# A change to a kernel

A Trainium2 kernel in raw Bass. Each change is traced through the code before it is run; then its result is given, and at the end why.

## The inputs

From the reference program:

~~~python
D_MODEL = 1024
BATCH = 1
SEQ = 512
DEPTH = 1
HEAD_DIM = 64
DSA_HEADS = 8
DIFF_HEADS = 4
DIFF_DIM = 64
IDX_HEADS = 8
IDX_DIM = 64
TOPK_MAX = 256
D_FF = 4 * D_MODEL
ROPE_THETA = 10000.0
EPS = 1e-6
Q_BLOCK = 128
NEG = -1e30
DSA_W = DSA_HEADS * HEAD_DIM
DIFF_W = DIFF_HEADS * 2 * DIFF_DIM
MIX_W = DSA_W + DIFF_W
IN_SIZES = (DSA_W, DSA_W, DSA_W,
            IDX_HEADS * IDX_DIM, IDX_DIM, IDX_HEADS,
            DIFF_W, DIFF_W, DIFF_W)
IN_COLS = int(sum(IN_SIZES))
SPLIT_POINTS = tuple(int(v) for v in np.cumsum(IN_SIZES)[:-1])
f32 = jnp.float32
N_HEADS_ATTN = 8
N_KV_HEADS = 2
HEAD_DIM_ATTN = 64
ATTN_GROUP = N_HEADS_ATTN // N_KV_HEADS
WINDOW = 128
ATTN_BLOCK = WINDOW
N_REL_BUCKETS = 32
REL_MAX_DISTANCE = 128
N_HEADS_MLSTM = 4
HEAD_DIM_MLSTM = 128
MLSTM_CHUNK = 64
CONV_WIDTH = 5
ATTN_Q_W = N_HEADS_ATTN * HEAD_DIM_ATTN
ATTN_KV_W = N_KV_HEADS * HEAD_DIM_ATTN
MLSTM_W = N_HEADS_MLSTM * HEAD_DIM_MLSTM
MLSTM_GATE_W = 2 * 2 * N_HEADS_MLSTM
def setup_inputs(seed=0):
    out = dict(first_inputs(seed))
    for name, value in second_inputs(seed + 1).items():
        if name != "x":
            out[name + "_2"] = value
    return out
def setup_inputs(seed=0):
    import zlib
    import numpy as np
    out = dict(_drawn_inputs(seed))
    spreads = {}
    factors = {'g_post_mix': 2.721,
     'g_pre_mlp': 2.857,
     'g_post_mlp': 2.903,
     'lambda_q1': 8.0,
     'norm1_g_2': 8.0,
     'attn_q_gain_2': 8.0,
     'attn_k_gain_2': 8.0,
     'attn_sink_2': 8.0,
     'rel_bias_table_2': 2.926,
     'mlstm_conv_b_2': 64.0,
     'mlstm_out_gain_2': 8.0,
     'merge_b_2': 8.0,
     'norm2_g_2': 4.714,
     'b_router_group_2': 5.27,
     'b_router_expert_2': 7.163}
    for name, (base, spread) in spreads.items():
        noise = np.random.default_rng([zlib.crc32(name.encode()), seed]).standard_normal(out[name].shape)
        drawn = base * np.exp(spread * noise) if base else spread * noise
        out[name] = __import__('jax').numpy.asarray(drawn.astype(out[name].dtype))
    for name, factor in factors.items():
        out[name] = (out[name] * factor).astype(out[name].dtype)
    return out
~~~

## The kernel

This version passes the check below. Parts that the changes do not touch are left out, as marked.

~~~python
import math
from contextlib import ExitStack
import numpy as np
import concourse.bass as bass
from concourse import mybir
F32 = mybir.dt.float32
I32 = mybir.dt.int32
ALU = mybir.AluOpType
ACT = mybir.ActivationFunctionType
AX = mybir.AxisListType
P = 128
D = 1024
SEQ = 512
NT = SEQ // P
KT = D // P
HD = 64
D_FF = 4 * D
FT = D_FF // P
# ... lines 19 to 37 left out
def build(nc, io, out):
    ctx = ExitStack()
    with ctx:
        def sb(name, shape, dt=F32):
            return ctx.enter_context(nc.sbuf_tensor(name, shape, dt))
        def sem(name):
            return ctx.enter_context(nc.semaphore(name))
        ps = ctx.enter_context(nc.psum_tensor("ps", [P, 8, 512], F32))
# ... lines 46 to 50 left out
        hT = sb("hT", [P, KT, SEQ])
        mix = sb("mix", [P, NT, D])
        yT = sb("yT", [P, KT, SEQ])
        cbuf = sb("cbuf", [P, 8 * 516])
        stage = sb("stage", [P, 2, D])
        smb = sb("smb", [P, 4, 512])
        ptb = sb("ptb", [P, 2, 512])
# ... lines 58 to 72 left out
        ssy, stdy, rsty = col(8), col(8), col(8)
# ... lines 74 to 79 left out
        wi_rows = smb[64:72, 0, :]
        lam_in = cbuf[:, 0:4 * HD].rearrange("p (n d) -> p n d", n=4)
# ... lines 82 to 85 left out
        qaT = R[:, 6656:8704].rearrange("p (c t) -> p c t", c=4)
        kaT = R[:, 8704:10752].rearrange("p (c t) -> p c t", c=4)
# ... lines 88 to 93 stand in the diff
        qkT = R[:, 0:4096].rearrange("p (c t) -> p c t", c=8)
        vext = R[:, 4096:6160].rearrange("p (i h e) -> p i h e", i=NT, h=4)
# ... lines 96 to 102 left out
        convin = cbuf[:, :].rearrange("p (c t) -> p c t", c=8)
        merged = cbuf[:, 0:4096].rearrange("p (c t) -> p c t", c=8)
# ... lines 105 to 193 left out
        C_UP = len(chunks)
        C_DOWN = C_UP + 8
# ... lines 196 to 198 left out
        C_MERGE = C_P2 + len(chunks2)
        C_WO2 = C_MERGE + 6
        def ring_view(c, k, n):
            return ring[c % 2][:, 0:k * n].rearrange("p (k n) -> p k n", k=k)
        def gates_view(c):
            return ring_view(c, KT, 272)[:, :, 256:272]
        def kv_view(c):
            return ring_view(c, KT, 272)[:, :, 0:256]
# ... lines 207 to 209 left out
        small_load = sem("small_load")
        gb_load = sem("gb_load")
# ... lines 212 to 218 stand in the diff
        turn_src, turn_done, turn_evac = sem("turn_src"), sem("turn_done"), sem("turn_evac")
        proj_done = sem("proj_done")
# ... lines 221 to 225 left out
        exp_done, diff_done = sem("exp_done"), sem("diff_done")
        probT_done, pt_ready, pv_done = sem("probT_done"), sem("pt_ready"), sem("pv_done")
# ... lines 228 to 234 stand in the diff
        vext_done, va2_done, sig_done = sem("vext_done"), sem("va2_done"), sem("sig_done")
        sq_done, ssb_done, hstd_done, qkn_done, kdup_done = (
# ... lines 237 to 264 left out
        ov = {n: sem(f"over_{n}") for n in ("wg", "wu", "wd", "id", "gather", "store", "free")}
        y_gather = [[sem(f"y_gather{c}_{i}") for i in range(NT)] for c in range(2)]
# ... lines 267 to 274 left out
        for chunk, dst in ((5, qaT), (6, kaT)):
# ... lines 276 to 281 left out
        C_GATES = b + 4
# ... lines 283 to 311 left out
        for n in range(NT):
            lo, hi = max(0, n - 1), min(NT, n + 2)
# ... lines 314 to 334 left out
        chunk_done = {}
        for g, it_ in enumerate(G1 + G2):
# ... lines 337 to 351 stand in the diff
        @block.sync
        def _(sp):
            for i in range(NT):
                sp.dma_start(x[:, i, :], io["x"][0, i * P:(i + 1) * P, :]).then_inc(x_load[i], 16)
            def load(c, src):
                if c >= 2:
                    sp.wait_ge(*chunk_done[c - 2])
                k, n = src.shape[1], src.shape[2]
                dst = kv_view(c) if c == C_GATES else ring_view(c, k, n)
                sp.dma_start(dst, src).then_inc(ring_load[c % 2], 16)
            def up_cols(at):
                return io["w_up"][0][:, at].rearrange("(k p) c -> p k c", p=P)
            row = 0
            for name, pattern in VECS:
                src = io[name][0].rearrange(pattern, p=P)
                sp.dma_start(vec_rows[row:row + src.shape[0], :], src).then_inc(gain_load, 16)
# ... lines 368 to 374 left out
            def small_in(dst, src):
                smalls.append(dst)
                sp.dma_start(dst, src, allow_slow_non_contiguous=True).then_inc(small_load, 16)
# ... lines 378 to 387 left out
            small_in(br[:, 0:NG], bcast(io["b_router_group_2"][0]))
            small_in(br[:, NG:NG + NE], bcast(io["b_router_expert_2"][0]))
# ... lines 390 to 402 stand in the diff
                     .rearrange("(k p) c -> p k c", p=P))
            for n, src in enumerate(chunks2):
                load(C_P2 + n, src)
                if C_P2 + n == C_GATES:
                    sp.dma_start(gates_view(C_GATES), cols_of(w2, GM, 16)).then_inc(gates_load, 16)
            for half in range(2):
                c = C_MERGE + 3 * half
                load(c, cols_of(w2, MG + 512 * half, 512))
                load(c + 1, cols_of(w2, MG + D + 512 * half, 512))
                c += 2
                sp.wait_ge(*chunk_done[c - 2])
                for j, (name, sm) in enumerate((("w_branch_attn_2", ring_load[c % 2]), ("w_branch_mlstm_2", branch_load))):
                    sp.dma_start(ring[c % 2][:, j * 2048:(j + 1) * 2048].rearrange("p (k n) -> p k n", k=4),
# ... lines 416 to 424 left out
            sp.wait_ge(turn_evac, 40)
            for j in range(3):
                sp.dma_start(views[0][j], source[j][0]).then_inc(loads[j][0], 16)
            slot_free = {c % 2: chunk_done[c] for c in (C_WO2, C_WO2 + 1)}
            first = C_WO2 % 2
            for j in (2, first, 1 - first):
                sp.wait_ge(*(slot_free[j] if j < 2 else (u_done, 8)))
                if j == 1 - first:
                    sp.wait_ge(turn_evac, 48)
                sp.dma_start(views[1][j], source[j][1]).then_inc(loads[j][1], 16)
            with sp.Fori(0, NE // 2 - 1) as it:
                for s in range(2):
                    e = it * 2 + (2 + s)
                    for j, used in enumerate((ex["gub"], ex["gub"], ex["downb"])):
                        sp.wait_ge(used, it * 2 + (s + 1))
                        sp.dma_start(views[s][j], source[j][e]).then_inc(loads[j][s], 16)
            sp.wait_ge(job_ready, 1)
            sp.wait_ge(ex["downb"], NE)
            n = sp.value_load(njobs[0:1, 0:1], min_val=0, max_val=MAXJOBS)
            with sp.If(n > 0):
                with sp.Fori(0, n) as j:
                    which = sp.value_load(jobs[0:1, bass.ds(j, 1)], min_val=0, max_val=NE - 1)
                    sp.wait_ge(ov["free"], j + 1)
                    for q, nm_ in enumerate(("wg", "wu", "wd")):
                        sp.dma_start(views[0][q], source[q][which]).then_inc(ov[nm_], 16)
# ... lines 450 to 454 left out
        def _(pool):
            step = [0]
            def then(ins):
                step[0] += 1
                ins.then_inc(zero_ready, 1)
                pool.wait_ge(zero_ready, step[0])
# ... lines 461 to 538 left out
        def _(pe):
            free_when = {}
            def take(*banks):
                for b in banks:
                    if b in free_when:
                        pe.wait_ge(*free_when.pop(b))
# ... lines 545 to 548 left out
            def turn(n, tiles=range(NT)):
                for i in tiles:
                    src = (mix if n in (T_MIX, T_BR) else None)
                    if n in NORM:
                        pe.wait_ge(turn_src, 4 * NORM[n] + i + 1)
                    elif n == T_MIX:
                        pe.wait_ge(o_evac, 2 * i + 2)
                    else:
                        pe.wait_ge(o_evac, 2 * NT + i + 1)
                        pe.wait_ge(mnorm_done, i + 1)
                    for half in range(2):
                        b = turn_bank(n, i, half)
                        take(b)
                        for k in range(4):
                            f = (4 * half + k) * P
                            t = src[:, i, f:f + P] if src is not None else stage[:, i % 2, f:f + P]
                            ins = pe.transpose(ps[:, b, k * P:(k + 1) * P], t, ident[:, :])
                        ins.then_inc(turn_done, 1)
                        turns[0] += 1
                        free_when[b] = (turn_evac, turns[0])
            chunk_seen = [-1]
            def use_chunk(c):
                if c != chunk_seen[0]:
                    pe.wait_ge(ring_load[c % 2], 16 * (c // 2 + 1))
                    chunk_seen[0] = c
# ... lines 574 to 582 left out
            for g, (kind, c, j, _) in enumerate(G1):
                bank = 4 + g % 4
                use_chunk(c)
                if kind in ("rope", "ki"):
# ... lines 587 to 589 left out
                    wv = ring_view(c, KT, 512 if kind == "rope" else 72)
# ... lines 591 to 593 left out
                elif kind == "val":
                    vals += 1
                    group(bank, val_done, vals)
                    wv = ring_view(c, KT, 512)
# ... lines 598 to 657 left out
            def token_out(c0, nchunk, lhs, when, n, evacs=None):
                for half in range(2):
                    for q in range(nchunk):
                        c = c0 + half * nchunk + q
                        use_chunk(c)
                        for i in range(NT):
                            bank = 2 * i + half
                            if evacs and half == 0 and q == 0:
                                if i == 1:
                                    turn(T_MIX, [3])
                                pe.wait_ge(turn_evac, evacs + 2 * (i + 1))
                            if q == 0:
                                take(bank)
                            for k in range(8):
                                ins = pe.matmul(ps[:, bank, :], lhs(8 * q + k, i), ring_view(c, KT, 512)[:, k, :],
                                                start=(q == 0 and k == 0), stop=(q == nchunk - 1 and k == 7))
                            if q == nchunk - 1:
                                ydone[0] += 1
                                ins.then_inc(y_done, 1)
# ... lines 677 to 716 stand in the diff
                q, = pending
                pending.clear()
# ... lines 719 to 723 left out
            def gate_rows_out():
                pe.wait_ge(gate_rows, 1)
                for q in range(2):
                    take(q)
# ... lines 728 to 740 left out
            for g, (kind, c, j) in enumerate(G2):
# ... lines 742 to 744 left out
                if kind in ("conv", "qnorm", "knorm", "om"):
# ... lines 746 to 754 left out
                    wv = kv_view(c) if kind == "knorm" else ring_view(c, KT, 512)
# ... lines 756 to 758 left out
                elif kind == "vm":
# ... lines 760 to 763 left out
                    pe.wait_ge(turn_evac, 24 + 2 * (j + 1))
# ... lines 765 to 844 left out
            bo = 0
# ... lines 846 to 967 left out
            pe.sem_inc(ov["free"], 1)
            with pe.If(n > 0):
                with pe.Fori(0, n) as j:
# ... lines 971 to 988 left out
                    pe.sem_inc(ov["free"], 1)
        @block.scalar
        def _(act):
            steps = [0]
            def then(ins):
                steps[0] += 1
                ins.then_inc(ac, 1)
                act.wait_ge(ac, steps[0])
            def sumsq(i, src, out_col, done, n_done):
                act.activation(ptb[:, :, :], src, ACT.Square, accum_out=out_col).then_inc(done, 1)
                act.wait_ge(done, n_done)
            def norm(n, i):
# ... lines 1001 to 1003 left out
                else:
                    act.wait_ge(x_ready, {T_MLP: 0, T_N1: 4, T_N2: 12}[n] + i + 1)
                sumsq(i, x[:, i, :].rearrange("p (a b) -> p a b", a=2), ss[:, q:q + 1], sumsq_done, q + 1)
                act.activation(std[:, q:q + 1], ss[:, q:q + 1], ACT.Sqrt, bias=epsc[:, 0:1], scale=1.0 / D
# ... lines 1008 to 1015 stand in the diff
                for a in range(NT + 1):
                    if a < NT:
                        y_norm(e, a)
                    if a >= 1:
                        norm(n, a - 1)
# ... lines 1021 to 1027 left out
            for g, (kind, _, _, dst) in enumerate(G1):
                bank = 4 + g % 4
                if kind in ("rope", "ki"):
# ... lines 1031 to 1040 left out
                    if kind == "ki":
                        act.wait_ge(rope_done, swaps)
                        act.activation(kiT[64:128, :], kiT[0:64, :], ACT.Copy).then_inc(ki_dup, 1)
                elif kind == "val":
                    act.wait_ge(proj_done, g + 1)
                    act.activation(dst, ps[:, bank, :], ACT.Copy).then_inc(val_done, 1)
# ... lines 1047 to 1053 left out
            def attention(us):
# ... lines 1055 to 1065 left out
                def take_turned(un):
# ... lines 1067 to 1070 left out
                    act.activation(ptb[:, u % 2, 0:un["w"]], ps[:, 4 + u % 2, 0:un["w"]], ACT.Copy).then_inc(pt_ready, 1)
                for a in range(len(us) + 6):
# ... lines 1073 to 1076 left out
                    for lag, part in ((4, 0), (5, 1)):
                        if 0 <= a - lag < len(us):
                            un = units[us[a - lag]]
                            if not (un["kind"] == "diff" and un["last"]):
                                continue
                            i = un["tile"]
                            if part == 0:
# ... lines 1084 to 1088 left out
                            else:
                                act.wait_ge(o_ss, i + 1)
                                act.activation(hstd[:, 4 * i:4 * i + 4], hss[:, 4 * i:4 * i + 4], ACT.Sqrt,
# ... lines 1092 to 1105 stand in the diff
                act.activation(qkT[:, c, :], qkT[:, c, :], ACT.Silu, bias=convb[:, c:c + 1]).then_inc(qk_ready, 1)
            def head_std(q):
# ... lines 1108 to 1112 left out
            for g, (kind, _, c) in enumerate(G2):
# ... lines 1114 to 1117 left out
                if kind == "conv":
                    act.activation(convin[:, convs, 2:514], src, ACT.Copy).then_inc(conv_in, 1)
# ... lines 1120 to 1134 left out
                elif kind == "va2":
                    act.wait_ge(gates_raw, c + 1)
                    act.activation(va2[:, 2 * c:2 * c + 2, :], src[:, 0:288].rearrange("p (t n) -> p t n", t=2)[:, :, 0:P],
                                   ACT.Copy).then_inc(va2_done, 1)
# ... lines 1139 to 1147 left out
                    act.activation(kdup[64:128, 0, :], kdup[0:64, 0, :], ACT.Copy).then_inc(kdup_done, 1)
                    act.activation(kdup[0:64, 1, :], kdup[64:128, 1, :], ACT.Copy).then_inc(kdup_done, 1)
# ... lines 1150 to 1157 left out
            for r in range(8):
# ... lines 1159 to 1162 left out
                for j in range(NT):
# ... lines 1164 to 1166 left out
                    lo, hi = ((j + 1) * P, 512) if dr == 0 else (0, j * P)
# ... lines 1168 to 1241 left out
        def _(dve):
            steps = [0]
            def then(ins):
                steps[0] += 1
                ins.then_inc(dv, 1)
                dve.wait_ge(dv, steps[0])
# ... lines 1248 to 1250 left out
            def take_turned(n, i):
                for half in range(2):
# ... lines 1253 to 1256 left out
                    dst = (yT if n == T_BR else hT)[:, 4 * half:4 * half + 4, i * P:(i + 1) * P]
                    if n == T_N2 or (n == T_BR and half == 0):
                        dve.tensor_copy(dst, src).then_inc(turn_evac, 1)
                    elif n == T_BR:
                        then(dve.tensor_tensor(dst, src, bc(gcol[:, 4, 4:8], P), ALU.mult))
                        dve.tensor_tensor(dst, dst, sigT[:, :, i * P:(i + 1) * P], ALU.mult).then_inc(turn_evac, 1)
                    else:
                        gi = {T_PRE: 0, T_MIX: 1, T_MLP: 2, T_N1: 3}[n]
                        dve.tensor_tensor(dst, src, bc(gcol[:, gi, 4 * half:4 * half + 4], P), ALU.mult
                                          ).then_inc(turn_evac, 1)
# ... lines 1267 to 1288 left out
            def add_normed(e, n, i):
                q = 4 * e + i
                dve.wait_ge(ystd, q + 1)
                then(dve.reciprocal(rsty[:, q:q + 1], stdy[:, q:q + 1]))
# ... lines 1293 to 1299 stand in the diff
            dve.wait_ge(const_ready, 1)
            then(dve.memset(epsc[:, :], EPS))
            dve.wait_ge(vecs_done, 1)
            for dst, at, n in ((gcol[:, 0, :], 0, 8), (gcol[:, 2, :], 8, 8), (gcol[:, 3, :], 16, 8), (gcol[:, 4, 4:8], 24, 4),
                               (gcol[:, 5, 0:1], 28, 1), (convb[:, :], 29, 8), (mergeb[:, :], 37, 16)):
                dve.tensor_copy(dst, ps[:, 7, at:at + n])
# ... lines 1306 to 1314 left out
            dve.sem_inc(lam_dot, 1)
# ... lines 1316 to 1330 left out
            for g, (kind, _, _, dst) in enumerate(G1):
                bank = 4 + g % 4
                if kind in ("rope", "ki"):
# ... lines 1334 to 1341 left out
                    dve.tensor_tensor(d_, d_, sw, ALU.add).then_inc(rope_done, 1)
# ... lines 1343 to 1369 left out
            def attention(us):
# ... lines 1371 to 1387 left out
                def difference(un):
# ... lines 1389 to 1395 left out
                    dve.scalar_tensor_tensor(out=a_, in0=b_, scalar=den[:, dc + 1:dc + 2], in1=a_,
                                             op0=ALU.mult, op1=ALU.add).then_inc(diff_done, 1)
# ... lines 1398 to 1408 left out
                def diff_squares(un):
                    i = un["tile"]
                    dve.wait_ge(o_sq, i + 1)
                    dve.tensor_reduce(hss[:, 4 * i:4 * i + 4], stage[:, 0, 0:512].rearrange("p (h e) -> p h e", h=4),
                                      AX.X, ALU.add).then_inc(o_ss, 1)
# ... lines 1414 to 1420 left out
                for a in range(len(us) + 7):
# ... lines 1422 to 1425 left out
                    for lag, kinds, part in ((4, ("topk", "window"), outputs), (5, ("diff",), diff_squares),
                                             (6, ("diff",), diff_outputs)):
                        if 0 <= a - lag < len(us) and units[us[a - lag]]["last"] and units[us[a - lag]]["kind"] in kinds:
                            part(units[us[a - lag]])
# ... lines 1430 to 1432 left out
            def epilog(e, n):
                dve.wait_ge(gb_load, 16 * (e + 1))
                for a in range(NT + 2):
                    if a < NT:
                        add_normed(e, n, a)
                    if 0 <= a - 1 < NT:
# ... lines 1439 to 1451 stand in the diff
                dve.memset(convin[:, :, a:a + 2], 0.0)
# ... lines 1453 to 1455 left out
            dve.tensor_tensor(bline, ps[0:8, 0, :], wmask, ALU.add).then_inc(bline_ready, 1)
# ... lines 1457 to 1471 left out
            for g, (kind, _, c) in enumerate(G2):
                g += len(G1)
                bank = bank2(g)
                if kind == "va2":
                    dve.wait_ge(proj_done, g + 1)
                    gbb = gateb[:, :].unsqueeze(1).broadcast_to([P, 2, 16])
                    dve.tensor_tensor(G[:, 2 * c:2 * c + 2, :], ps[:, bank, 0:288].rearrange("p (t n) -> p t n", t=2)[:, :, P:144],
                                      gbb, ALU.add).then_inc(gates_raw, 1)
# ... lines 1480 to 1493 left out
                elif kind == "conv":
                    dve.wait_ge(conv_in, convs + 1)
                    acc = qkT[:, convs, :]
# ... lines 1497 to 1540 left out
            def weigh(r):
                for j in range(NT):
                    dve.wait_ge(qk_done, 4 * (r // 2) + j + 1)
                    lo, hi = (j * P, 512) if r % 2 == 0 else (0, (j + 1) * P)
                    if j == 0:
                        dve.wait_ge(wexp_done, 7 * (r + 1))
                    dve.scalar_tensor_tensor(out=E[:, r % 2, j, lo:hi], in0=ps[:, j, lo:hi], scalar=DM ** -0.5,
                                             in1=E[:, r % 2, j, lo:hi], op0=ALU.mult, op1=ALU.mult).then_inc(sw_done, 1)
            def head_sum(r):
# ... lines 1550 to 1558 left out
                for b_ in range(2):
                    dst = mix[:, 2 * b_:2 * b_ + 2, at]
                    tmp = stage[:, 0, b_ * 256:(b_ + 1) * 256].rearrange("p (c e) -> p c e", c=2)
# ... lines 1562 to 1579 left out
            for a in range(NT + 1):
                if a < NT:
                    dve.wait_ge(msq_done, a + 1)
                    at = 16 + 4 * a
                    dve.tensor_reduce(hss[:, at:at + 4], stage[:, a % 2, 0:512].rearrange("p (h e) -> p h e", h=4),
                                      AX.X, ALU.add).then_inc(mss_done, 1)
                if a >= 1:
# ... lines 1587 to 1590 left out
                    mv = mix[:, i, 512:1024].rearrange("p (h e) -> p h e", h=4)
                    dve.tensor_tensor(mv, mv, bc(hrs[:, at:at + 4], DM), ALU.mult).then_inc(mnorm_done, 1)
            dve.wait_ge(sig_done, 4)
            for i in range(NT):
                take_turned(T_BR, i)
# ... lines 1596 to 1609 stand in the diff
                add_half(0, i)
# ... lines 1611 to 1619 left out
            then(dve.tensor_scalar(r_place, iot[:, 0:8], -64.0, None, ALU.add))
# ... lines 1621 to 1634 left out
            dve.tensor_tensor(r_gd, gl, bc(r_gm, NG), ALU.subtract).then_inc(r_exp, 1)
# ... lines 1636 to 1641 left out
            dve.tensor_tensor(r_dv, r_v2, r_v1, ALU.subtract).then_inc(r_exp, 1)
# ... lines 1643 to 1647 left out
            dve.tensor_tensor(msel[:, 2, :, :], msel[:, 0, :, :], msel[:, 1, :, :], ALU.add).then_inc(sel_ready, 1)
# ... lines 1649 to 1793 left out
~~~

## The check

Each version is built for the chip and then run in the instruction-level simulator with its race detector on. The run must end, and the outputs must be finite and agree with the reference within bounds. A version can fail by a data race, a semaphore race, a deadlock, NaN or inf, wrong values, a read of memory that it has not written, or a refusal by the build. The simulator fills memory that was never written with NaN and refuses most reads of bytes that still belong to an earlier tile.

## Change 1, to the kernel above

~~~diff
--- before.py
+++ after.py
@@ -88,6 +88,10 @@
         vd = R[:, 10752:12800].rearrange("p (i c) -> p i c", i=NT)
         va = R[:, 12800:14848].rearrange("p (i c) -> p i c", i=NT)
         uT = R[:, 0:FT * 512].rearrange("p (f t) -> p f t", f=FT)
+        w_sum = cbuf[:, 0:4096].rearrange("p (s k c) -> p s k c", s=4, k=4)
+        h_sum = yT[:, :, :].rearrange("p (s a) (h t) -> p s (a h) t", s=4, h=2)
+        u_sum = mix[:, :, :].rearrange("p s (k t) -> p s k t", k=4)
+        y_mlp = yT[:, :, :].rearrange("p (i a) b -> p i a b", a=2)
         idx_s = cbuf[:, 0:1536].rearrange("p (i t) -> p i t", i=3)
         dmask = cbuf[:, 1536:3072].rearrange("p (i t) -> p i t", i=3)
         rbuf = cbuf[:, 3072:4096].rearrange("p (s t) -> p s t", s=2)
@@ -212,7 +216,9 @@
         gain_load, vecs_done, vecs_taken = sem("gain_load"), sem("vecs_done"), sem("vecs_taken")
         ring_load = [sem(f"ring_load{s}") for s in range(2)]
         branch_load, gates_load = sem("branch_load"), sem("gates_load")
-        down_used = sem("down_used")
+        up_prod, up_kept, up_read, u_out = sem("up_prod"), sem("up_kept"), sem("up_read"), sem("u_out")
+        w_sums, t_sums = sem("w_sums"), sem("t_sums")
+        down_prod, down_kept, down_read = sem("down_prod"), sem("down_kept"), sem("down_read")
         dv = sem("dv")
         ac = sem("ac")
         sumsq_done, std_done = sem("sumsq_done"), sem("std_done")
@@ -228,7 +234,6 @@
         o_sq, o_ss, o_std, o_evac = sem("o_sq"), sem("o_ss"), sem("o_std"), sem("o_evac")
         y_done, x_ready = sem("y_done"), sem("x_ready")
         ysumsq, ystd = sem("ysumsq"), sem("ystd")
-        up_done, up_relu, up_free = sem("up_done"), sem("up_relu"), sem("up_free")
         gates_raw, gate_abs, gate_rows = sem("gates_raw"), sem("gate_abs"), sem("gate_rows")
         conv_in, conv_done, qk_ready = sem("conv_in"), sem("conv_done"), sem("qk_ready")
         vone_done = sem("vone_done")
@@ -337,15 +342,25 @@
             chunk_done[it_[1]] = (proj_done, g + 1)
         for half in range(2):
             chunk_done[C_WO + half] = (y_done, 4 * (half + 1))
-            for q in range(4):
-                chunk_done[C_DOWN + 4 * half + q] = ((down_used, 3 * half + q + 1) if q < 3 else
-                                                     (y_done, 8 + 4 * (half + 1)))
             for br_ in range(2):
                 chunk_done[C_MERGE + 3 * half + br_] = (proj_done, len(G1) + len(G2) + 8 * half + 4 * (br_ + 1))
-            chunk_done[C_MERGE + 3 * half + 2] = (y_done, 16 + 4 * (half + 1))
-            chunk_done[C_WO2 + half] = (y_done, 24 + 4 * (half + 1))
+            chunk_done[C_MERGE + 3 * half + 2] = (y_done, 8 + 4 * (half + 1))
+            chunk_done[C_WO2 + half] = (y_done, 16 + 4 * (half + 1))
         for q in range(8):
-            chunk_done[C_UP + q] = (up_done, 4 * (q + 1))
+            chunk_done[C_UP + q] = (up_prod, 7 * (q + 1))
+            chunk_done[C_DOWN + q] = (down_prod, 7 * (q + 1))
+        PRODUCTS = ("P1", "P2", "P5", "P6", "P3", "P7", "P4")
+        READ_BY = dict(P2=1, P6=2, P3=4, P7=5, P5=6, P4=7)
+        def up_bank(c, name):
+            return (4 + 7 * c + PRODUCTS.index(name)) % 8
+        def up_bank_free(c, name):
+            p = PRODUCTS.index(name)
+            if p == 0:
+                return up_read, 7 * (c - 1)
+            if p == 1:
+                return up_kept, c
+            return up_read, 7 * (c - 1) + READ_BY[PRODUCTS[p - 1]]
+        DOWN_BANK = dict(P1=4, P2=5, P5=6, P6=7, P3=0, P7=1, P4=2)
         T_PRE, T_MIX, T_MLP, T_N1, T_BR, T_N2 = range(6)
         NORM = {T_PRE: 0, T_MLP: 1, T_N1: 2, T_N2: 3}
         block = ctx.enter_context(nc.Block())
@@ -390,13 +405,8 @@
             assert len(smalls) == N_SMALL, len(smalls)
             for c in range(2, C_UP):
                 load(c, chunks[c])
-            for n in range(2):
+            for n in range(8):
                 load(C_UP + n, up_cols(slice(n * 512, (n + 1) * 512)))
-            with sp.Fori(0, 3) as it:
-                for s in range(2):
-                    sp.wait_ge(up_done, it * 8 + 4 * (s + 1))
-                    sp.dma_start(ring_view(s, KT, 512), up_cols(bass.ds(it * 1024 + (2 + s) * 512, 512))
-                                 ).then_inc(ring_load[s], 16)
             for n in range(8):
                 half, q = n // 4, n % 4
                 load(C_DOWN + n, io["w_down"][0][q * 1024:(q + 1) * 1024, half * 512:(half + 1) * 512]
@@ -677,40 +687,82 @@
                                 free_when[bank] = when(i, half)
                                 if half == 1 and i >= 2:
                                     turn(n, [i - 2])
-                            elif i == NT - 1:
-                                ins.then_inc(down_used, 1)
             token_out(C_WO, 1, lambda k, i: hT[:, k, i * P:(i + 1) * P], lambda i, half: (x_ready, i + 1), T_MLP, evacs=8)
-            use_chunk(C_UP)
-            pe.wait_ge(turn_evac, 20)
-            for part in range(2):
-                if part == 1:
-                    pe.wait_ge(turn_evac, 24)
-                for j in range(4):
-                    if part == 0:
-                        take(4 + j)
-                    for k in range(KT):
-                        ins = pe.matmul(ps[:, 4 + j, 256 * part:256 * part + 256],
-                                        ring_view(C_UP, KT, 512)[:, k, j * P:(j + 1) * P],
-                                        hT[:, k, 256 * part:256 * part + 256], start=(k == 0), stop=(k == KT - 1))
-                    if part == 0 and j in (0, 2):
-                        turn(T_MLP, [2 + j // 2])
-                    if part == 1:
-                        ins.then_inc(up_done, 1)
-            def up_chunk(s, load, free):
-                pe.wait_ge(ring_load[s], load)
-                for j in range(4):
-                    f = 4 * s + j
-                    pe.wait_ge(up_free, free + (f + 1))
-                    for k in range(KT):
-                        ins = pe.matmul(ps[:, 4 + f % 4, :], ring_view(s, KT, 512)[:, k, j * P:(j + 1) * P],
-                                        hT[:, k, :], start=(k == 0), stop=(k == KT - 1))
-                    ins.then_inc(up_done, 1)
-            up_chunk(1, 16 * ((C_UP + 1) // 2 + 1), 0)
-            with pe.Fori(1, 4) as it:
-                for s in range(2):
-                    up_chunk(s, it * 16 + 16 * ((C_UP + s) // 2 + 1), it * 8)
-            pe.wait_ge(up_free, FT + 4)
-            token_out(C_DOWN, 4, lambda k, i: uT[:, k, i * P:(i + 1) * P], lambda i, half: (x_ready, 4 + i + 1), T_N1)
+            def up_chunk(c):
+                wv = ring_view(C_UP + c, KT, 512)
+                def product(name, lhs, rhs, between=()):
+                    bank = up_bank(c, name)
+                    if bank in free_when:
+                        take(bank)
+                    else:
+                        pe.wait_ge(*up_bank_free(c, name))
+                    for j in range(2):
+                        for k in range(4):
+                            ins = pe.matmul(ps[:, bank, 256 * j:256 * j + 256], lhs[:, k, j * P:(j + 1) * P], rhs[:, k, :],
+                                            start=(j == 0 and k == 0), stop=(j == 1 and k == 3))
+                        if len(between) > j:
+                            turn(T_MLP, [between[j]])
+                    ins.then_inc(up_prod, 1)
+                use_chunk(C_UP + c)
+                if c == 0:
+                    pe.wait_ge(turn_evac, 20)
+                product("P1", wv[:, 0:4, 0:256], hT[:, 0:4, 0:256], (2, 3) if c == 0 else ())
+                product("P2", wv[:, 4:8, 0:256], hT[:, 4:8, 0:256])
+                pe.wait_ge(w_sums, 4 * c + 1)
+                pe.wait_ge(t_sums, 1)
+                product("P5", w_sum[:, 0], h_sum[:, 0])
+                pe.wait_ge(w_sums, 4 * c + 2)
+                pe.wait_ge(t_sums, 2)
+                product("P6", w_sum[:, 1], h_sum[:, 1])
+                pe.wait_ge(w_sums, 4 * c + 3)
+                product("P3", w_sum[:, 3], hT[:, 4:8, 256:512])
+                pe.wait_ge(w_sums, 4 * c + 4)
+                pe.wait_ge(t_sums, 3)
+                product("P7", w_sum[:, 2], h_sum[:, 2])
+                pe.wait_ge(t_sums, 4)
+                product("P4", wv[:, 4:8, 256:512], h_sum[:, 3])
+            for c in range(8):
+                up_chunk(c)
+            def down_chunk(n):
+                half, q = n // 4, n % 4
+                wv = ring_view(C_DOWN + n, KT, 512)
+                lo, hi = slice(8 * q, 8 * q + 4), slice(8 * q + 4, 8 * q + 8)
+                def product(name, lhs, rhs):
+                    bank = DOWN_BANK[name]
+                    if n == 0:
+                        pe.wait_ge(*up_bank_free(8, name))
+                    elif n == 4:
+                        pe.wait_ge(*((down_kept, 1) if name == "P1" else (down_read, READ_BY[name])))
+                    for t in range(2):
+                        for k in range(4):
+                            ins = pe.matmul(ps[:, bank, 256 * t:256 * t + 256], lhs[:, k, t * P:(t + 1) * P], rhs[:, k, :],
+                                            start=(q == 0 and t == 0 and k == 0),
+                                            stop=(q == 3 and t == 1 and k == 3))
+                    ins.then_inc(down_prod, 1)
+                use_chunk(C_DOWN + n)
+                if half == 0:
+                    pe.wait_ge(u_out, 8 * (q + 1))
+                product("P1", uT[:, lo, 0:256], wv[:, 0:4, 0:256])
+                product("P2", uT[:, hi, 0:256], wv[:, 4:8, 0:256])
+                pe.wait_ge(w_sums, 32 + 4 * n + 1)
+                pe.wait_ge(t_sums, 4 + 4 * n + 1)
+                product("P5", u_sum[:, 0], w_sum[:, 0])
+                pe.wait_ge(w_sums, 32 + 4 * n + 2)
+                pe.wait_ge(t_sums, 4 + 4 * n + 2)
+                product("P6", u_sum[:, 1], w_sum[:, 1])
+                pe.wait_ge(t_sums, 4 + 4 * n + 3)
+                product("P3", u_sum[:, 3], wv[:, 4:8, 256:512])
+                pe.wait_ge(w_sums, 32 + 4 * n + 3)
+                pe.wait_ge(t_sums, 4 + 4 * n + 4)
+                product("P7", u_sum[:, 2], w_sum[:, 2])
+                pe.wait_ge(w_sums, 32 + 4 * n + 4)
+                product("P4", uT[:, hi, 256:512], w_sum[:, 3])
+            for n in range(8):
+                down_chunk(n)
+            for name in PRODUCTS:
+                free_when[DOWN_BANK[name]] = (down_kept, 2) if name == "P1" else (down_read, 7 + READ_BY[name])
+            free_when[3] = (up_read, 56)
+            turn(T_N1, [0, 1])
             count = dict(conv=0, vm=0, qn=0, om=0)
             pending = []
             def norm_sums():
@@ -1008,8 +1060,12 @@
                                ).then_inc(std_done, 1)
             def y_norm(e, i):
                 q = 4 * e + i
-                act.wait_ge(y_done, 8 * e + 4 + i + 1)
-                sumsq(i, ps[:, 2 * i:2 * i + 2, :], ssy[:, q:q + 1], ysumsq, q + 1)
+                if e == 0:
+                    act.wait_ge(y_done, 4 + i + 1)
+                    sumsq(i, ps[:, 2 * i:2 * i + 2, :], ssy[:, q:q + 1], ysumsq, q + 1)
+                else:
+                    act.wait_ge(down_read, 11 if i < 2 else 14)
+                    sumsq(i, y_mlp[:, i], ssy[:, q:q + 1], ysumsq, q + 1)
                 act.activation(stdy[:, q:q + 1], ssy[:, q:q + 1], ACT.Sqrt, bias=epsc[:, 0:1], scale=1.0 / D
                                ).then_inc(ystd, 1)
             def y_norm_then(e, n):
@@ -1092,14 +1148,21 @@
                                                bias=epsc[:, 0:1], scale=1.0 / P).then_inc(o_std, 1)
             attention(ALL1)
             y_norm_then(0, T_MLP)
-            with act.Fori(0, 4) as it:
-                for f in range(8):
-                    act.wait_ge(up_done, it * 8 + (f + 1))
-                    act.activation(smb[:, f % 4, :], ps[:, 4 + f % 4, :], ACT.Relu).then_inc(up_relu, 1)
-            act.wait_ge(up_free, FT + 4)
+            def keep(dst, bank, after, n, done):
+                act.wait_ge(after, n)
+                act.activation(dst, ps[:, bank, :], ACT.Copy).then_inc(done, 1)
+            for c in range(8):
+                if c:
+                    act.wait_ge(up_read, 7 * (c - 1) + 2)
+                keep(smb[:, 0, :], up_bank(c, "P1"), up_prod, 7 * c + 1, up_kept)
+            act.wait_ge(up_read, 51)
+            for half in range(2):
+                if half:
+                    act.wait_ge(down_read, 2)
+                keep(smb[:, 0, :], DOWN_BANK["P1"], down_prod, 28 * half + 22, down_kept)
+            y_norm_then(1, T_N1)
             act.dma_start(onehot, io["bucket_onehot"]).then_inc(onehot_load, 16)
             act.dma_start(wmask, io["window_mask"]).then_inc(onehot_load, 16)
-            y_norm_then(1, T_N1)
             convs = qn = 0
             def silu(c):
                 act.wait_ge(conv_done, c + 1)
@@ -1293,7 +1356,8 @@
                 if i >= 2:
                     dve.wait_ge(turn_done, 8 * n + 2 * (i - 2) + 2)
                 st = stage[:, i % 2, :]
-                then(dve.scalar_tensor_tensor(out=st.rearrange("p (a b) -> p a b", a=2), in0=ps[:, 2 * i:2 * i + 2, :],
+                then(dve.scalar_tensor_tensor(out=st.rearrange("p (a b) -> p a b", a=2),
+                                              in0=ps[:, 2 * i:2 * i + 2, :] if e == 0 else y_mlp[:, i],
                                               scalar=rsty[:, q:q + 1], in1=gb[:, :].rearrange("p (a b) -> p a b", a=2),
                                               op0=ALU.mult, op1=ALU.mult))
                 dve.tensor_tensor(x[:, i, :], x[:, i, :], st, ALU.add).then_inc(x_ready, 1)
@@ -1439,13 +1503,146 @@
                         norm_stage(n, a - 1)
                     if 0 <= a - 2:
                         take_turned(n, a - 2)
+            def wide(v):
+                return v.rearrange("p (a b) -> p a b", a=2)
+            def weight_sums_up(c):
+                wv = ring_view(C_UP + c, KT, 512)
+                a11, a12, a21, a22 = (wv[:, 4 * k:4 * k + 4, 256 * n:256 * n + 256] for n in range(2) for k in range(2))
+                dve.wait_ge(ring_load[(C_UP + c) % 2], 16 * ((C_UP + c) // 2 + 1))
+                used = 7 * (c - 1)
+                if c:
+                    dve.wait_ge(up_prod, used + 3)
+                dve.tensor_tensor(w_sum[:, 0], a21, a22, ALU.add).then_inc(w_sums, 1)
+                yield
+                if c:
+                    dve.wait_ge(up_prod, used + 4)
+                dve.wait_ge(w_sums, 4 * c + 1)
+                dve.tensor_tensor(w_sum[:, 1], w_sum[:, 0], a11, ALU.subtract).then_inc(w_sums, 1)
+                yield
+                if c:
+                    dve.wait_ge(up_prod, used + 5)
+                dve.wait_ge(w_sums, 4 * c + 2)
+                dve.tensor_tensor(w_sum[:, 3], a12, w_sum[:, 1], ALU.subtract).then_inc(w_sums, 1)
+                yield
+                if c:
+                    dve.wait_ge(up_prod, used + 6)
+                dve.tensor_tensor(w_sum[:, 2], a11, a21, ALU.subtract).then_inc(w_sums, 1)
+                yield
+            def sums_down(n):
+                half, q = n // 4, n % 4
+                wv = ring_view(C_DOWN + n, KT, 512)
+                b11, b12, b21, b22 = (wv[:, 4 * k:4 * k + 4, 256 * c:256 * c + 256] for k in range(2) for c in range(2))
+                a11, a12, a21, a22 = (uT[:, 8 * q + 4 * k:8 * q + 4 * k + 4, 256 * t:256 * t + 256]
+                                      for t in range(2) for k in range(2))
+                prod, used = (down_prod, 7 * (n - 1)) if n else (up_prod, 49)
+                w0, t0 = 32 + 4 * n, 4 + 4 * n
+                dve.wait_ge(ring_load[(C_DOWN + n) % 2], 16 * ((C_DOWN + n) // 2 + 1))
+                dve.wait_ge(prod, used + 3)
+                dve.tensor_tensor(w_sum[:, 0], b12, b11, ALU.subtract).then_inc(w_sums, 1)
+                dve.wait_ge(u_out, 8 * (q + 1))
+                dve.tensor_tensor(u_sum[:, 0], a21, a22, ALU.add).then_inc(t_sums, 1)
+                yield
+                dve.wait_ge(prod, used + 4)
+                dve.wait_ge(w_sums, w0 + 1)
+                dve.tensor_tensor(w_sum[:, 1], b22, w_sum[:, 0], ALU.subtract).then_inc(w_sums, 1)
+                dve.wait_ge(t_sums, t0 + 1)
+                dve.tensor_tensor(u_sum[:, 1], u_sum[:, 0], a11, ALU.subtract).then_inc(t_sums, 1)
+                yield
+                dve.wait_ge(prod, used + 5)
+                dve.wait_ge(t_sums, t0 + 2)
+                dve.tensor_tensor(u_sum[:, 3], a12, u_sum[:, 1], ALU.subtract).then_inc(t_sums, 1)
+                yield
+                dve.wait_ge(prod, used + 6)
+                dve.tensor_tensor(w_sum[:, 2], b22, b12, ALU.subtract).then_inc(w_sums, 1)
+                dve.tensor_tensor(u_sum[:, 2], a11, a21, ALU.subtract).then_inc(t_sums, 1)
+                yield
+                dve.wait_ge(prod, used + 7)
+                dve.wait_ge(w_sums, w0 + 2)
+                dve.tensor_tensor(w_sum[:, 3], w_sum[:, 1], b21, ALU.subtract).then_inc(w_sums, 1)
+                yield
+            for _ in weight_sums_up(0):
+                pass
             epilog(0, T_MLP)
-            dve.sem_inc(up_free, 4)
-            with dve.Fori(0, 4) as it:
-                for f in range(8):
-                    dve.wait_ge(up_relu, it * 8 + (f + 1))
-                    dve.tensor_tensor(uT[:, bass.ds(it * 8 + f, 1), :], smb[:, f % 4:f % 4 + 1, :],
-                                      smb[:, f % 4:f % 4 + 1, :], ALU.mult).then_inc(up_free, 1)
+            b11, b12, b21, b22 = (hT[:, 4 * k:4 * k + 4, 256 * t:256 * t + 256] for k in range(2) for t in range(2))
+            dve.wait_ge(turn_evac, 24)
+            dve.tensor_tensor(h_sum[:, 0], b12, b11, ALU.subtract).then_inc(t_sums, 1)
+            dve.wait_ge(t_sums, 1)
+            dve.tensor_tensor(h_sum[:, 1], b22, h_sum[:, 0], ALU.subtract).then_inc(t_sums, 1)
+            dve.tensor_tensor(h_sum[:, 2], b22, b12, ALU.subtract).then_inc(t_sums, 1)
+            dve.wait_ge(t_sums, 2)
+            dve.tensor_tensor(h_sum[:, 3], h_sum[:, 1], b21, ALU.subtract).then_inc(t_sums, 1)
+            s1, acc, both, spare = (smb[:, n, :] for n in range(4))
+            def square(f, t, tmp):
+                dve.scalar_tensor_tensor(out=uT[:, f:f + 2, t:t + 256], in0=wide(tmp), scalar=0.0, in1=wide(tmp),
+                                         op0=ALU.max, op1=ALU.mult).then_inc(u_out, 1)
+            for c in range(8):
+                following = weight_sums_up(c + 1) if c < 7 else sums_down(0)
+                bank = {name: ps[:, up_bank(c, name), :] for name in PRODUCTS}
+                read = 7 * c
+                dve.wait_ge(up_kept, c + 1)
+                dve.wait_ge(up_prod, read + 2)
+                dve.tensor_tensor(ptb[:, 0, :], s1, bank["P2"], ALU.add).then_inc(up_read, 1)
+                if c < 7:
+                    next(following)
+                dve.wait_ge(up_read, read + 1)
+                square(4 * c, 0, ptb[:, 0, :])
+                dve.wait_ge(up_prod, read + 4)
+                dve.tensor_tensor(acc, s1, bank["P6"], ALU.add).then_inc(up_read, 1)
+                if c < 7:
+                    next(following)
+                dve.wait_ge(up_read, read + 2)
+                dve.tensor_tensor(both, acc, bank["P5"], ALU.add).then_inc(up_read, 1)
+                if c < 7:
+                    next(following)
+                dve.wait_ge(up_prod, read + 5)
+                dve.wait_ge(up_read, read + 3)
+                dve.tensor_tensor(ptb[:, 1, :], both, bank["P3"], ALU.add).then_inc(up_read, 1)
+                dve.wait_ge(up_prod, read + 6)
+                dve.tensor_tensor(acc, acc, bank["P7"], ALU.add).then_inc(up_read, 1)
+                if c < 7:
+                    next(following)
+                square(4 * c, 256, ptb[:, 1, :])
+                dve.wait_ge(up_read, read + 5)
+                dve.tensor_tensor(spare, acc, bank["P5"], ALU.add).then_inc(up_read, 1)
+                dve.wait_ge(up_prod, read + 7)
+                dve.tensor_tensor(ptb[:, 0, :], acc, bank["P4"], ALU.subtract).then_inc(up_read, 1)
+                dve.wait_ge(up_read, read + 6)
+                square(4 * c + 2, 256, spare)
+                dve.wait_ge(up_read, read + 7)
+                square(4 * c + 2, 0, ptb[:, 0, :])
+                for _ in following:
+                    pass
+            for n in range(8):
+                half, last = n // 4, n % 4 == 3
+                following = sums_down(n + 1) if n < 7 else iter(())
+                read = 7 * half
+                col_ = [y_mlp[:, 2 * t:2 * t + 2, half, 256 * c:256 * c + 256] for t in range(2) for c in range(2)]
+                if last:
+                    dve.wait_ge(down_prod, 7 * n + 2)
+                    dve.wait_ge(down_kept, half + 1)
+                    dve.tensor_tensor(col_[0], wide(s1), wide(ps[:, DOWN_BANK["P2"], :]), ALU.add).then_inc(down_read, 1)
+                next(following, None)
+                if last:
+                    dve.wait_ge(down_prod, 7 * n + 4)
+                    dve.tensor_tensor(acc, s1, ps[:, DOWN_BANK["P6"], :], ALU.add).then_inc(down_read, 1)
+                    dve.wait_ge(down_read, read + 2)
+                    dve.tensor_tensor(both, acc, ps[:, DOWN_BANK["P5"], :], ALU.add).then_inc(down_read, 1)
+                next(following, None)
+                if last:
+                    dve.wait_ge(down_prod, 7 * n + 5)
+                    dve.wait_ge(down_read, read + 3)
+                    dve.tensor_tensor(col_[1], wide(both), wide(ps[:, DOWN_BANK["P3"], :]), ALU.add).then_inc(down_read, 1)
+                next(following, None)
+                if last:
+                    dve.wait_ge(down_prod, 7 * n + 6)
+                    dve.tensor_tensor(acc, acc, ps[:, DOWN_BANK["P7"], :], ALU.add).then_inc(down_read, 1)
+                    dve.wait_ge(down_read, read + 5)
+                    dve.tensor_tensor(col_[3], wide(acc), wide(ps[:, DOWN_BANK["P5"], :]), ALU.add).then_inc(down_read, 1)
+                next(following, None)
+                if last:
+                    dve.wait_ge(down_prod, 7 * n + 7)
+                    dve.tensor_tensor(col_[2], wide(acc), wide(ps[:, DOWN_BANK["P4"], :]), ALU.subtract).then_inc(down_read, 1)
+                next(following, None)
             epilog(1, T_N1)
             dve.memset(vext[:, :, :, DM:DM + 1], 1.0).then_inc(vone_done, 1)
             for a in (0, 514):
@@ -1596,14 +1793,14 @@
             for half in range(2):
                 for j in range(4):
                     bo = 4 * half + j
-                    dve.wait_ge(y_done, 16 + bo + 1)
+                    dve.wait_ge(y_done, 8 + bo + 1)
                     dve.wait_ge(gate_sig, 8 * half + 4 + j + 1)
                     a_, b_ = merged[:, bo, :], stage[:, 0, (j % 2) * 512:(j % 2) * 512 + 512]
                     dve.tensor_tensor(a_, gates[:, 0, j, :], ps[:, (2 * bo) % 4, :], ALU.mult)
                     then(dve.tensor_tensor(b_, gates[:, 1, j, :], ps[:, (2 * bo + 1) % 4, :], ALU.mult))
                     dve.tensor_tensor(a_, a_, b_, ALU.add).then_inc(u_done, 1)
             def add_half(half, i):
-                dve.wait_ge(y_done, 24 + 4 * half + i + 1)
+                dve.wait_ge(y_done, 16 + 4 * half + i + 1)
                 at = x[:, i, half * 512:(half + 1) * 512]
                 dve.tensor_tensor(at, at, ps[:, 2 * i + half, :], ALU.add).then_inc(x_ready, 1)
             for i in range(NT):
~~~

### Trace

1. Hunks in order.
   - Views: `w_sum` on cbuf, `h_sum` and `y_mlp` on yT, `u_sum` on mix.
   - Semaphores: four removed (`down_used`, `up_done`, `up_relu`, `up_free`), nine added.
   - `chunk_done` for up and down chunks, the y_done offsets, and the bank tables.
   - Sync: eight unrolled up loads instead of two plus a loop.
   - PE: seven products per chunk; `free_when` and `turn(T_N1, [0, 1])` at the end.
   - ACT: `y_norm(1)` reads `y_mlp`; `keep` copies P1 to `smb[:, 0, :]`; the onehot/wmask DMAs move after `y_norm_then(1, T_N1)`.
   - DVE: `add_normed` source, weight/token sums, recombination, y_done offsets 16→8 and 24→16.

2. Algebra, up. With a(n,k) from wv and b(k,t) from hT: w_sum[0]=a21+a22, [1]=that−a11, [3]=a12−[1], [2]=a11−a21. h_sum is b12−b11, b22−[0], b22−b12, [1]−b21. P1=a11·b11, P2=a12·b21, P3=w_sum[3]·b22, P4=a22·h_sum[3], and P5, P6, P7 pair equal indices. Outputs are P1+P2; P1+P6+P5+P3; P1+P6+P7+P5; P1+P6+P7−P4. These are the four Winograd blocks. They go to (4c,0), (4c,256), (4c+2,256), (4c+2,0), which matches feature half n and token half t. max(x,0)·x is the old squared relu.

3. Algebra, down. A is tokens × k from uT, B is k × columns from wv, with the same formulas; P3 takes b22 and P4 takes `uT[:, hi, 256:512]`. Products are linear, so accumulating over q and recombining only at q=3 is exact in form. `y_mlp[:, 2*t:2*t+2, half, ...]` is [P,2,256], matching bank columns 256·t + column. Shapes agree.

4. PSUM flags. Only the first matmul of a bank has start; the second 256 columns begin with start False. The Trainium skill says the first-matmul flag clears bits over the whole bank and that a later write finding a clear bit overwrites, so the second half is right. In down, start occurs at q==0 only, and later chunks add. The transposes between the halves of P1, c=0 (bank 4): can one land in bank 4? The old code already turned tile 2 and tile 3 while bank 4 held a half-finished result, so their banks are not 4.

5. Up banks: bank = (4+7c+p)%8. c=0: 4,5,6,7,0,1,2; c=1: 3,4,5,6,7,0,1; c=7: 5,6,7,0,1,2,3. The prior holder is product p−1 of c−1, and for p=0 product 6 of c−2. `up_bank_free` gives READ_BY[p−1], `up_kept` c for P1's bank, and 7(c−1) for p=0. At c=0, and at P1 of c=1, is the bank in `free_when`? token_out registers all eight (2i+half) and each turn re-registers, so take() is used. P5 is read at 3 and 6; READ_BY is 6. All closed.

6. Down banks: n=0 uses `up_bank_free(8, ...)`, and bank (60+p)%8 equals DOWN_BANK. n=4 waits `down_kept` 1 or the matching down_read. Bank 3 was last held by P4 of c=7, read at up_read 56; `free_when[3]` says 56.

7. w_sum reuse. Up readers are P5(3), P6(4), P3(5), P7(6); rewrites of [0],[1],[3],[2] wait used+3,+4,+5,+6. In down, [2] is read by P7(6) and [3] by P4(7), with waits +6 and +7. u_sum [0],[1],[3],[2] wait +3,+4,+5,+6. Increment order up is [0],[1],[3],[2] and PE waits 1,2,3,4 for P5, P6, P3, P7. Down order is [0],[1],[2],[3]; PE waits 1,2,3,4 for P5, P6, P7, P4. t_sums: h order 0,1,2,3, with P7 at 3 and P4 at 4; down order u0,u1,u3,u2, with P3 at 3 and P7 at 4. Correct.

8. Ring slots. A reload of C_UP+c+2 waits up_prod 7(c+1). DVE also reads the slot, but P7 waited w_sums 4c+4, so those reads precede. In down, P4 waits 32+4n+4. Loads of one slot are serialized, so `ring_load` counts are unambiguous.

9. Is there a cycle? DVE at c waits only on products of c and the load of c+1, which needs up_prod 7c. PE's chunk-c products wait on reads of c−1 or earlier, and on sums made during c−1. ACT keep c waits up_read 7(c−1)+2. At c=0, `weight_sums_up(0)` stands before the epilog; load C_UP needs the y_done of an earlier output chunk, whose T_MIX evacuation precedes the epilog in DVE order. P1 waits turn_evac 20, then turns tiles 2, 3, and DVE's wait for 24 can be met. At c=7 `sums_down(0)` runs after the squares, needing up_prod up to 56. No cycle.

10. DVE read-after-write. The Trainium skill warns that pipeline drain does not make same-engine reads safe, so each needs a wait. `both` waits read+2, P3's sum read+3, spare read+5, and the squares wait read+1, and after spare and P4 read+6 and read+7. `square(4 * c, 256, ptb[:, 1, :])` reads a sum numbered read+4 with no explicit wait there: does anything cover it? For c<7 the fourth next() waits up_prod, not up_read. Between lie `acc+P7` (read+5) and, for c<7, the w_sum[2] write, none waited.

11. Following step 10: before the square the last up_read wait is read+3. No wait for read+4 stands between `ptb[:, 1, :]`'s write and its read. The intervening wait up_prod read+6 is signalled by PE, and P7 does not depend on up_read of this chunk; w_sums 4c+4 does not either. So the read has no ordering semaphore on any trip. One DVE instruction does intervene (`acc+P7`). The Trainium skill lists one intervening DVE op as removing the stale read, but as a measurement of hardware.

12. Is that style in passing code? In the merge loop `a_` is written, then `then(b_)` waits on a later increment before reading. gcol copies likewise end under later waits. There the wait covers the earlier op. In the new code no such cover exists for ptb[:,1]. A detector that orders same-engine accesses only by waits would report it on c=0. In down the analogous lines wait: col_[3] waits read+5, and col_[2] uses acc under the same wait.

13. Other handovers. ACT reads `y_mlp` at down_read 11 (tiles 0,1) and 14 (tiles 2,3): col_[1] is 11 and col_[2] is 14, correct. s1: ACT waits 51 before down and 2 between halves. onehot now follows down_read 14. y_done is 8+8+8, and the offsets follow. Convin and vext memsets follow down_prod 56.

14. Everything else is consistent. The one uncovered access is the read of `ptb[:, 1, :]` in the second square, on every chunk. Whether the detector demands a wait past one intervening operation decides the result. The heavy self-waits elsewhere (`then`, `dve.wait_ge(t_sums, 1)`) suggest that it does. The forecast is a data race between the P3 sum and its square.

Verdict before the run: it fails with a data race (chance of passing: 36 in 100).

### Result

The version failed with a data race.

~~~text
RaceCondition: Single-core race (core 0)
READ(ptb) without proper synchronization with prior op WRITE(ptb) which is DVE instruction #553, but this READ is only synchronized with DVE instructions through #551.
Prior Instruction I-6882 : DVE TensorTensor wait:S[up_read]>=3 out=[dt.float32@ptb_set+512:[[1024, 128], [1, 512]]] in=[dt.float32@smb_set+1024:[[2048, 128], [1, 512]], dt.float32@ps_set:[[4096, 128], [1, 512]]] op=AluOpType.add  update:S[up_read]++1
Current Instruction I-6887 : DVE TensorScalarPtr out=[dt.float32@W_set+8448:[[24576, 128], [512, 2], [1, 256]]] in=[dt.float32@ptb_set+512:[[1024, 128], [1, 512]], 0, dt.float32@ptb_set+512:[[1024, 128], [1, 512]]] op0=AluOpType.max reverse0=False op1=AluOpType.mult reverse1=False apply_transpose=False is_tensor_scalar_addr=False is_scalar_tensor_tensor=True is_tensor_tensor_scan=False negate_second_output=False  update:S[u_out]++1
~~~

## Trying a fix

Steps 10 and 11 already found this: DVE instruction #553 is the P3 sum into `ptb[:, 1, :]`, which carries increment read+4. The square reads it synchronized only through #551. The repair needs a wait that includes read+4, and the existing wait for read+5, one line lower, includes it.

~~~diff
--- before.py
+++ after.py
@@ -1602,6 +1602,6 @@
                 if c < 7:
                     next(following)
+                dve.wait_ge(up_read, read + 5)
                 square(4 * c, 256, ptb[:, 1, :])
-                dve.wait_ge(up_read, read + 5)
                 dve.tensor_tensor(spare, acc, bank["P5"], ALU.add).then_inc(up_read, 1)
                 dve.wait_ge(up_prod, read + 7)
~~~

Only five increments of this chunk stand before the moved wait, so read+5 includes the P3 sum's write as well as `acc`. The same wait still precedes `spare`. No count changes, and both awaited sums are already issued, so no cycle appears. The remaining risk lies behind the first fault: the down products, the moved mask loads, or float32 rounding of the seven-product form near a routing choice. Chance of passing: 77 in 100.

The patched version failed with a data race.

~~~text
RaceCondition: Single-core race (core 0)
WRITE(ptb) without proper synchronization with prior op READ(ptb) which is DVE instruction #560, but this WRITE is only synchronized with DVE instructions through #558.
Prior Instruction I-6895 : DVE TensorScalarPtr wait:S[up_read]>=7 out=[dt.float32@W_set+9216:[[24576, 128], [512, 2], [1, 256]]] in=[dt.float32@ptb_set:[[1024, 128], [1, 512]], 0, dt.float32@ptb_set:[[1024, 128], [1, 512]]] op0=AluOpType.max reverse0=False op1=AluOpType.mult reverse1=False apply_transpose=False is_tensor_scalar_addr=False is_scalar_tensor_tensor=True is_tensor_tensor_scan=False negate_second_output=False  update:S[u_out]++1
Current Instruction I-6898 : DVE TensorTensor wait:S[up_prod]>=9 out=[dt.float32@ptb_set:[[1024, 128], [1, 512]]] in=[dt.float32@smb_set:[[2048, 128], [1, 512]], dt.float32@ps_set+2048:[[4096, 128], [1, 512]]] op=AluOpType.add  update:S[up_read]++1
~~~

### A second try, on top of the first

The first cause holds: the read of `ptb[:, 1, :]` no longer fails, and a later fault shows. DVE #560 is chunk 0's last square, which reads `ptb[:, 0, :]` after up_read 7 and raises u_out to 4. The refused write is chunk 1's P2 sum, which waits up_prod 9. The newest DVE wait is read+7, carried by the P4 subtraction #558, so the square is unawaited: `square` signals only u_out, and no DVE wait in the loop counts u_out. The change reuses `ptb[:, 0, :]` across chunks without that handover. Chunk c has to wait for u_out 4*c before its first write. The other temporaries are safe: the P4 write is covered by read+5, `ptb[:, 1, :]` by read+7, and `spare` by the next chunk's read+5. In down, the w_sums and t_sums waits cover each rewrite.

~~~diff
--- before.py
+++ after.py
@@ -1580,4 +1580,6 @@
                 bank = {name: ps[:, up_bank(c, name), :] for name in PRODUCTS}
                 read = 7 * c
+                if c:
+                    dve.wait_ge(u_out, 4 * c)
                 dve.wait_ge(up_kept, c + 1)
                 dve.wait_ge(up_prod, read + 2)
~~~

Each chunk raises u_out four times and its last square carries the fourth, so 4*c puts every earlier square before the new write. Those squares are already issued, so no cycle forms, and the multiples of 8 awaited on PE fall at chunk ends. The down phase has not run yet: a missed handover there, the mask loads moved after `y_norm_then(1, T_N1)`, or rounding near a routing choice could still fail it. Chance of passing: 74 in 100.

The patched version passed the check.

The pass confirms both diagnoses for the checker; the patched version was not run on a chip. It removes both reported races with real waits, and Winograd stays. It gives up issuing the square before the P7 sum ends, and the next P2 sum before the previous chunk's last square ends. "no DVE wait in the loop counts `u_out`" is false: at c=7 `sums_down(0)` waits for 8, too late for any `ptb` rewrite of that loop. "In down, the w_sums and t_sums waits cover each rewrite" does not hold at n=7, where `following` is empty: there the wait for `down_read` `read + 3` covers the P7 sum's rewrite of `acc`.

## Why change 1 failed

The rule comes from the messages: the detector does not take issue order alone for order between two DVE accesses. A read of bytes that DVE wrote needs a wait that covers the write, or an explicit drain between the two, and a rewrite of bytes that DVE read needs a wait that covers the read, or such a drain. The second rule is the one the first fault hid: `square` signals on a semaphore of its own, so a count of sums says nothing of a square issued after the last counted sum.

Before the change each square read `smb`, which ACT had filled. DVE waited for ACT through `up_relu`, and the way back ran through `up_free`, PE and `up_done`, so no value passed from DVE to DVE through scratch there.

On a chip, the Trainium skill (VectorE page) says that drain alone does not make such a read safe, but that one intervening DVE op removed the stale read in measurements. Before the square of `ptb[:, 1, :]` the P7 sum always intervenes, so for that read likely only the checker objects.

The trace in hindsight. The forecast was right. Steps 10 and 11 decided it: they found the exact pair, and step 12 rightly put it at c=0.

- Step 9, "DVE at c waits only on products of c and the load of c+1": it also waits for ACT through `up_kept`, c + 1.
- Step 14, "The one uncovered access": the second run refutes it. The trace matched reads to their writes in the scratch buffers, but did not check the rewrite of `ptb[:, 0, :]` in the next trip against the last square's read. P4's rewrite of the same half within a trip needed no added wait: the wait for `read + 5` already covers the earlier `square(4 * c, 0, ptb[:, 0, :])`.

The result settles the doubt in step 14: intervening operations do not satisfy the detector.

To carry over. When a change chains several Vector operations through scratch buffers, match each read to its producing write and check that between them stands an explicit drain, or a wait that counts the increment of that write, of a later compute operation on the same engine (not of a `sem_inc` or nop), or of work that waited for either. Do the same for each rewrite and the last read before it, across loop trips too; the wait need not be on the semaphore that the reader signals. A higher-numbered wait after the access, or a wait on another engine that does not depend on the earlier one, does not cover it.
